# A change to a kernel

A Trainium2 kernel in raw Bass. Each change is traced through the code before it is run; then its result is given, and at the end why.

## The inputs

From the reference program:

~~~python
D_MODEL = 1024
BATCH = 1
SEQ = 512
DEPTH = 4
CHUNK = 64
N_META = 16
N_MIXERS = 3
N_POOL_LAYERS = (DEPTH + 2) // 3
N_DIFF_LAYERS = (DEPTH + 1) // 3
N_CONV_LAYERS = DEPTH // 3
POOL_WINDOWS = (2, 4, 8, 16)
POOL_GROUP = D_MODEL // len(POOL_WINDOWS)
DA_HEADS = 8
DA_HEAD_DIM = D_MODEL // (2 * DA_HEADS)
Q_BLOCK = 128
REL_BUCKETS = 32
REL_MAX_DIST = 128
CONV_WIDTH = 31
FFN_HIDDEN = ((8 * D_MODEL + 3 * 256 - 1) // (3 * 256)) * 256
RMS_EPS = 1e-6
LN_EPS = 1e-5
SUBLN_EPS = 1e-5
kernel_name = 'hybrid_pool_diffattn_conformer_trunk'
_drawn_inputs = setup_inputs
def setup_inputs(seed: int = 0) -> dict:
    key = jax.random.key(seed)
    ks = jax.random.split(key, 32)
    D, F = D_MODEL, FFN_HIDDEN
    return {
        'x': _normal(ks[0], (BATCH, SEQ, D), 1.0),
        'meta_tokens': _normal(ks[1], (N_META, D), 1.0),
        'norm_mix_g': 1.0 + _normal(ks[2], (DEPTH, D), 0.05),
        'norm_ffn_g': 1.0 + _normal(ks[3], (DEPTH, D), 0.05),
        'final_norm_g': 1.0 + _normal(ks[4], (D,), 0.05),
        'rel_bias_table': _normal(ks[5], (REL_BUCKETS, DA_HEADS), 0.5),
        'pool_w': _normal(ks[6], (N_POOL_LAYERS, len(POOL_WINDOWS), POOL_GROUP, POOL_GROUP), POOL_GROUP ** -0.5),
        'pool_b': _normal(ks[7], (N_POOL_LAYERS, D), 0.02),
        'pool_scale': 0.5 + _normal(ks[8], (N_POOL_LAYERS, D), 0.05),
        'attn_w_qkv': _normal(ks[9], (N_DIFF_LAYERS, D, 3 * D), D ** -0.5),
        'attn_w_o': _normal(ks[10], (N_DIFF_LAYERS, D, D), D ** -0.5),
        'attn_lambda_q1': _normal(ks[11], (N_DIFF_LAYERS, DA_HEAD_DIM), 0.1),
        'attn_lambda_k1': _normal(ks[12], (N_DIFF_LAYERS, DA_HEAD_DIM), 0.1),
        'attn_lambda_q2': _normal(ks[13], (N_DIFF_LAYERS, DA_HEAD_DIM), 0.1),
        'attn_lambda_k2': _normal(ks[14], (N_DIFF_LAYERS, DA_HEAD_DIM), 0.1),
        'attn_subln_g': 1.0 + _normal(ks[15], (N_DIFF_LAYERS, 2 * DA_HEAD_DIM), 0.05),
        'conv_w_in': _normal(ks[16], (N_CONV_LAYERS, D, 2 * D), D ** -0.5),
        'conv_b_in': _normal(ks[17], (N_CONV_LAYERS, 2 * D), 0.02),
        'conv_dw_w': _normal(ks[18], (N_CONV_LAYERS, CONV_WIDTH, D), CONV_WIDTH ** -0.5),
        'conv_dw_b': _normal(ks[19], (N_CONV_LAYERS, D), 0.02),
        'conv_ln_g': 1.0 + _normal(ks[20], (N_CONV_LAYERS, D), 0.05),
        'conv_ln_b': _normal(ks[21], (N_CONV_LAYERS, D), 0.02),
        'conv_w_out': _normal(ks[22], (N_CONV_LAYERS, D, D), D ** -0.5),
        'conv_b_out': _normal(ks[23], (N_CONV_LAYERS, D), 0.02),
        'ffn_w_gate': _normal(ks[24], (DEPTH, D, F), D ** -0.5),
        'ffn_w_up': _normal(ks[25], (DEPTH, D, F), D ** -0.5),
        'ffn_w_down': _normal(ks[26], (DEPTH, F, D), F ** -0.5),
    }
def setup_inputs(seed=0):
    import zlib
    import numpy as np
    out = dict(_drawn_inputs(seed))
    spreads = {}
    factors = {'conv_b_in': 6.062, 'conv_dw_b': 3.624, 'conv_ln_b': 6.416, 'conv_b_out': 4.35}
    for name, (base, spread) in spreads.items():
        noise = np.random.default_rng([zlib.crc32(name.encode()), seed]).standard_normal(out[name].shape)
        drawn = base * np.exp(spread * noise) if base else spread * noise
        out[name] = __import__('jax').numpy.asarray(drawn.astype(out[name].dtype))
    for name, factor in factors.items():
        out[name] = (out[name] * factor).astype(out[name].dtype)
    return out
~~~

## The kernel

This version passes the check below. Parts that the changes do not touch are left out, as marked.

~~~python
import math
from contextlib import ExitStack
import numpy as np
import concourse.bass as bass
from concourse import mybir
F32 = mybir.dt.float32
F32R = mybir.dt.float32r
I32 = mybir.dt.int32
ALU = mybir.AluOpType
ACT = mybir.ActivationFunctionType
ds = bass.ds
P = 128
D = 1024
SEQ = 512
META = 16
TOK = META + SEQ
HALF = TOK // 2
NB = D // P
PAIRS = NB // 2
NF = 2816 // P
HEADS = 8
HEAD_DIM = 64
BUCKETS = 32
MAX_DIST = 128
CHUNK = 64
TAPS = 31
TENSOR_TAPS = 13
UPAD = TAPS - 1
WINDOWS = (2, 4, 8, 16)
PADW = META + TOK
QT = SEQ // P
RMS_EPS, LN_EPS, SUBLN_EPS = 1e-6, 1e-5, 1e-5
LAM_INIT = 0.8 - 0.6 * math.exp(-0.3 * 1)
SLOT = 1024
SLOTS = 4
DOWN_SPLIT = (6, 6, 5, 5)
SPILL = 512 - HALF - META
MASKED = -1e30
LOWEST = -3e38
RSQRT_SEED = 0x5F3759DF
REL0 = -(TOK - 1)
REL_N = P - REL0
REL_PITCH = 656
BIAS0 = META + 3 * P
(ROW_MIX, ROW_FFN, ROW_POOL_B, ROW_POOL_S, ROW_CONV_IN, ROW_DW, ROW_DWB, ROW_LNG, ROW_LNB,
 ROW_CONV_OUT, ROW_SUBLN) = 0, 4, 8, 10, 12, 14, 45, 46, 47, 48, 49
# ... lines 47 to 53 stand in the diff
def t5_bucket(rel):
    half, exact = BUCKETS // 2, BUCKETS // 4
    n = abs(rel)
    if n >= exact:
        ratio = np.log(np.float32(n) / np.float32(exact)) / np.float32(math.log(MAX_DIST / exact))
        n = min(exact + int(np.float32(ratio * np.float32(half - exact))), half - 1)
    return n + (half if rel > 0 else 0)
def bucket_runs():
    runs = []
    for i in range(REL_N):
        b = t5_bucket(REL0 + i)
        if runs and runs[-1][2] == b:
            runs[-1][1] += 1
        else:
            runs.append([i, 1, b])
    return runs
def plan():
    cols, first = [], {}
    def phase(name, sizes):
        first[name] = len(cols)
        cols.extend(sizes)
        assert len(cols) % SLOTS == 0
    for layer in range(4):
        if layer in (0, 3):
            phase(f"pool{layer}", [512] * 4)
        if layer == 1:
            phase("attn", [1024, 1024, 512, 512] * HEADS)
            phase("attn_out", [1024] * NB)
        if layer == 2:
            phase("conv_in", [1024] * (2 * NB))
            phase("conv_out", [1024] * NB)
        phase(f"up{layer}", [1024] * (2 * NF))
        phase(f"down{layer}", [n * P for n in DOWN_SPLIT] * NB)
    return cols, first
class Placer:
    def __init__(self, nc, offset, end):
        self.nc, self.offset, self.end = nc, offset, end
    def __call__(self, name, shape, dt=F32):
        tensor = self.nc.alloc_sbuf_tensor_at(name, shape, dt, offset=self.offset)
        self.offset += -(-4 * int(np.prod(shape[1:])) // 32) * 32
        assert self.offset <= self.end, (name, self.offset - self.end)
        return tensor
class Memory:
    def __init__(self, nc, ctx):
        words = nc.sbuf_bytes_remaining // 4 - 16
        base = -(-nc.sbuf_base // 32) * 32
        end = nc.sbuf_base + 4 * words
        ctx.enter_context(nc.sbuf_tensor("arena", [P, words], F32))
        new = Placer(nc, base, end)
        self.h = new("h", [P, NB * TOK])
        y_at = new.offset
        self.y_hi = new("y_hi", [P, NB * TOK], F32R)
# ... lines 106 to 114 left out
        self.square = new("square", [P, TOK])
# ... lines 116 to 133 left out
        self.x_square = new("x_square", [P, NB * TOK])
# ... lines 135 to 170 left out
        self.o_diag = self.square
# ... lines 172 to 192 left out
        self.cv_square = new("cv_square", [P, NB * TOK])
# ... lines 194 to 206 left out
class Semaphores:
    def __init__(self, sem):
# ... lines 209 to 263 left out
        self.square_ready = sem("square_ready")
# ... lines 265 to 288 left out
def squares_before(r):
    return NB * sum(x in SUMS_OF_PAIRS + SUMS_OF_SQUARES for x in range(r))
# ... lines 291 to 305 left out
def trunk(nc, a, out):
# ... lines 307 to 309 left out
    with ctx:
# ... lines 311 to 318 left out
        def blk(t, d, t0=0, n=TOK):
            return t[:, ds(d * TOK + t0, n)]
# ... lines 321 to 326 left out
        def _(sp):
# ... lines 328 to 331 left out
            for row, name in ((ROW_MIX, "norm_mix_g"), (ROW_FFN, "norm_ffn_g"), (ROW_POOL_B, "pool_b"),
# ... lines 333 to 359 left out
            def load_out(name, w, split, per_round):
                t0 = first[name]
                per = per_round * len(split)
                with sp.Fori(0, NB // per_round) as i:
                    for c in range(per):
                        k0, n = sum(split[:c % len(split)]), split[c % len(split)]
                        free(t0 + c, i, per)
                        load(t0 + c, i, per, columns(w, k0 * P, n * P, i * (per_round * P) + (c // len(split)) * P),
                             0, n * P)
            def load_ffn(layer):
                load_pairs(f"up{layer}", a["ffn_w_gate"][layer], a["ffn_w_up"][layer], NF)
                load_out(f"down{layer}", a["ffn_w_down"][layer], DOWN_SPLIT, 2)
            load_pool("pool0", 0)
            for n, name in enumerate(("attn_lambda_q1", "attn_lambda_k1", "attn_lambda_q2", "attn_lambda_k2")):
                sp.dma_start(m.lam_rows[:, n, :], a[name].to_broadcast([P, HEAD_DIM])).then_inc(s.lam_in, 16)
            with nc.allow_non_contiguous_dma(reason="256 values, once"):
                sp.dma_start(m.table[:, :], a["rel_bias_table"].rearrange("b h -> h b")).then_inc(s.table_in, 16)
            load_ffn(0)
            t0 = first["attn"]
            w = a["attn_w_qkv"][0]
            with sp.Fori(0, HEADS) as i:
                for c, (k0, n, c0) in enumerate(((0, 8, 0), (0, 8, D), (0, 4, 2 * D), (4, 4, 2 * D))):
                    free(t0 + c, i, 4)
                    load(t0 + c, i, 4, columns(w, k0 * P, n * P, i * P + c0), 0, n * P)
            load_out("attn_out", a["attn_w_o"][0], (8,), 4)
            load_ffn(1)
            w = a["conv_w_in"][0]
            load_pairs("conv_in", w[:, 0:D], w[:, D:2 * D], NB)
            load_out("conv_out", a["conv_w_out"][0], (8,), 4)
            load_ffn(2)
            load_pool("pool3", 1)
            load_ffn(3)
            sp.wait_ge(s.tile_used, tiles)
            sp.dma_start(m.gain_rows[:, :], a["final_norm_g"].rearrange("(o n) -> o n", o=1).to_broadcast([P, D]))\
                .then_inc(s.gain_in, 16)
            for i in range(QT):
                sp.wait_ge(s.out_ready, i + 1)
                sp.dma_start(out[0, i * P:(i + 1) * P, :], m.out_rows[:, i, :]).then_inc(s.out_done, 16)
            sp.wait_ge(s.out_done, 16 * QT)
        @block.gpsimd
        def _(pool):
            pool.memset(m.vec_rows[:, :], 0.0).then_inc(s.vec_zeroed, 1)
            pool.memset(m.ident[:, :], 0.0)
            pool.memset(m.ones[:, :], 1.0)
            for t in range(META):
                pool.memset(m.inv_count[:, t:t + 1], 1.0 / (t + 1))
            padded = (m.pool_z, m.pool_s0, m.pool_s1, m.wide_z, m.wide_s0, m.wide_s1)
            for t in padded:
                pool.memset(t[:, :, 0:META], 0.0)
            pool.drain()
            pool.affine_select(out=m.ident[:, :], in_=m.ident[:, :], compare_op=ALU.not_equal, fill=1.0, base=0,
                               pattern=[[-1, P]], channel_multiplier=1).then_inc(s.consts_ready, 1)
            def sum_squares(r, hn):
                wait(pool, s.token_sums, r)
                wait(pool, s.rstd_sums, r)
                pool.memset(m.sumsq[:, :], 0.0)
                pool.drain()
# ... lines 417 to 423 stand in the diff
                        pool.drain()
                        square = m.square[:, :]
                    pool.tensor_tensor(m.sumsq[:, :], m.sumsq[:, :], square, ALU.add).then_inc(s.sumsq_ready, 1)
                    pool.drain()
            def sum_windows(which):
                pool.wait_ge(s.pool_read, 4 * which + 1)
                src = m.wide_z
                for level in range(4):
                    dst = (m.wide_s0, m.wide_s1)[level % 2]
                    back = 1 << level
                    if level > 0:
                        pool.drain()
                    e = pool.tensor_tensor(dst[:, :, META:], src[:, :, META:], src[:, :, META - back:PADW - back],
                                           ALU.add)
                    src = dst
                e.then_inc(s.wide_summed, 1)
            pool.wait_ge(s.table_in, 16)
            pool.memset(m.rel[:, REL_N:], 0.0)
            for i0, n, b in bucket_runs():
                last = pool.tensor_copy(m.rel[:, i0:i0 + n], m.table[:, b:b + 1].to_broadcast([HEADS, n]))
            pool.drain().then_inc(s.rel_ready, 1)
            sum_windows(0)
            sum_squares(R_FFN0, H_POOL0)
            sum_squares(R_ATTN, H_FFN0)
            pool.wait_ge(s.tile_used, first["attn"])
            pool.wait_ge(s.rel_out, 16)
            pool.dma_start(m.bias[:, :].rearrange("p (h n) -> p h n", h=HEADS),
                           bass.AP(rel_dram.tensor, -REL0 - BIAS0, [[REL_PITCH - 1, P], [P * REL_PITCH, HEADS], [1, TOK]]))\
                .then_inc(s.bias_in, 16)
            pool.memset(m.weights_meta[:, :], 0.0)
            pool.memset(m.row_sum[:, :], 1.0)
            pool.wait_ge(s.bias_in, 16)
            for hd in range(HEADS):
                pool.memset(m.bias[0:CHUNK, hd * TOK + BIAS0 + CHUNK:(hd + 1) * TOK], MASKED)
            pool.drain()
            pool.tensor_copy(m.bias_cur[:, :], m.bias[:, 0:TOK]).then_inc(s.bias_cur_ready, 1)
            def row_factors(hd):
                x, r, t = m.o_x[:, :], m.o_r[:, :], m.o_t[:, :]
                pool.wait_ge(s.o_guessed, hd + 1)
                for step in range(3):
                    if step > 0:
                        pool.drain()
                    pool.tensor_tensor(t, r, r, ALU.mult)
                    pool.drain()
                    pool.tensor_tensor(t, t, x, ALU.mult)
                    pool.drain()
                    pool.tensor_scalar(t, t, -0.5, 1.5, ALU.mult, ALU.add)
                    pool.drain()
                    pool.tensor_tensor(r, t, r, ALU.mult)
                pool.drain()
# ... lines 474 to 486 left out
            with pool.Fori(0, NB - 1) as d:
                pool.wait_ge(s.cv_ready, d + 1)
                pool.tensor_tensor(m.cv_sum[:, :], m.cv_sum[:, :], blk(m.cv, d), ALU.add).then_inc(s.cv_summed, 1)
                pool.drain()
            sum_squares(R_FFN2, H_CONV)
# ... lines 492 to 498 left out
            sum_squares(R_FFN3, H_POOL3)
            sum_squares(R_FINAL, H_FFN3)
        @block.tensor
        def _(pe):
# ... lines 503 to 516 left out
            def sum_squares(r, square, between=None):
                nth = SUMS_OF_PAIRS.index(r)
                for j in range(PAIRS):
# ... lines 520 to 522 left out
                    for n, t in enumerate((0, 128, 256, 384, TOK - P)):
                        mm = pe.matmul(ps[:, 7, n * PAIRS + j:n * PAIRS + j + 1], blk(square, 2 * j, t, P),
                                       m.ones[:, 0:1], start=True, stop=True)
                mm.then_inc(s.token_sums, 1)
            def spread_rstd(r):
                pe.wait_ge(s.diag_ready, r + 1)
                for hf in range(2):
                    mm = pe.matmul(ps[:, 6 + hf, 0:HALF], m.ones[:, :], m.square[:, hf * HALF:(hf + 1) * HALF],
                                   start=True, stop=True)
                mm.then_inc(s.rstd_sums, 1)
            def pool_layer(name, which, r, yn, hn):
                pe.wait_ge(s.h_ready, NB * hn)
                if r in SUMS_OF_PAIRS:
                    sum_squares(r, m.x_square)
                else:
                    sum_tokens(r)
                for n, g in enumerate(POOL_ORDER):
# ... lines 540 to 546 left out
                    for mo in range(2):
                        for k in range(2):
                            mm = chunk(4 * (n % 2) + 2 * mo, HALF, t % SLOTS, k * 2 * P + mo * P,
                                       operand(m.y_hi, 2 * g + k, 0, HALF), operand(m.y_lo, 2 * g + k, 0, HALF),
# ... lines 551 to 564 left out
            def pair_layer(name, n, e0, r, yn, hn, t0, half, conv=False):
                tile0 = first[name]
                def head_by_blocks():
                    which = int(r == R_FFN3)
                    pe.wait_ge(s.pool_read, 4 * which + 4)
                    pe.wait_ge(s.lo_ready, tile0 + 2)
                    for k in range(NB):
                        pe.wait_ge(s.y_ready, NB * yn + k + 1)
                        for c in range(2):
                            mm = chunk(2 * c, half, (tile0 + c) % SLOTS, k * P, operand(m.y_hi, k, t0, half),
# ... lines 575 to 578 left out
                def pairs(i, head, pars=range(2)):
                    for par in pars:
# ... lines 581 to 587 left out
                        for c in range(2):
# ... lines 589 to 596 left out
                            for k in range(NB):
                                if head and par == 0 and c == 0:
                                    pe.wait_ge(s.y_ready, NB * yn + k + 1)
                                mm = chunk(base + 2 * c, half, t % SLOTS, k * P, operand(m.y_hi, k, t0, half),
# ... lines 601 to 610 left out
                if r in SUMS_OF_SQUARES:
# ... lines 612 to 619 left out
            def out_layer(name, hn, x_hi, x_lo, split, per_round, ready, ready0, entry, t0=0, half=HALF):
                tile0 = first[name]
                per = per_round * len(split)
                def round_of(i, head):
                    for g in range(per_round):
# ... lines 625 to 627 left out
                        else:
                            pe.wait_ge(s.h_ready, i * per_round + (NB * hn + g - 1))
# ... lines 630 to 641 left out
                with pe.Fori(1, NB // per_round) as i:
                    round_of(i, False)
            def conv_out():
                tile0 = first["conv_out"]
                def part(g, k):
                    mm = chunk(2 * (g % 4), HALF, (tile0 + g) % SLOTS, k * P, operand(m.cv_hi, k, 0, HALF),
                               operand(m.cv_lo, k, 0, HALF), k == 0, k == NB - 1)
                    if k == NB - 1:
                        mm.then_inc(s.tile_used, 1)
                for g in range(4):
                    pe.wait_ge(s.lo_ready, tile0 + g + 1)
                for k in range(NB - 2):
                    pe.wait_ge(s.cv_lo_ready, k + 1)
                    for g in range(4):
                        part(g, k)
                pe.wait_ge(s.cv_lo_ready, NB)
                for g in range(NB):
                    if g >= 4:
                        pe.wait_ge(s.lo_ready, tile0 + g + 1)
                        pe.wait_ge(s.h_ready, NB * H_CONV + g - 3)
                    for k in range(NB - 2 if g < 4 else 0, NB):
                        part(g, k)
# ... lines 664 to 668 left out
            def project(h, par, c, k0, k1):
# ... lines 670 to 678 left out
                for k in range(k0, k1):
# ... lines 680 to 685 left out
                    mm = chunk(proj_banks(par, c), HALF, t % SLOTS, kk * P, operand(m.y_hi, k, 0, HALF),
# ... lines 687 to 864 left out
            ffn(0, R_FFN0, Y_FFN0, H_POOL0)
# ... lines 866 to 874 left out
            def fill(n):
                for _ in range(n):
                    pe.matmul(ps[:, 0, 0:HALF], m.y_hi[:, 0:P], m.y_hi[:, 0:HALF], start=True, stop=True)
# ... lines 878 to 883 left out
            for hf in range(2):
                mm = pe.matmul(ps[:, 4 + hf, 0:HALF], m.ones[:, :], blk(m.cv, NB - 1, hf * HALF, HALF),
# ... lines 886 to 888 left out
            sum_squares(R_LN, m.cv_square, lambda: fill(4))
# ... lines 890 to 892 left out
            conv_out()
            ffn(2, R_FFN2, Y_FFN2, H_CONV)
            pool_layer("pool3", 1, R_POOL3, Y_POOL3, H_POOL3)
            ffn(3, R_FFN3, Y_FFN3, H_POOL3, META, SEQ)
# ... lines 897 to 907 left out
        def ahead(name, n_groups, per_group, rounds):
            t0 = first[name]
            def tiles_of(last, g):
                shift = (rounds - 1) * (n_groups // rounds) * per_group if last else 0
                base = t0 + 2 + g * per_group
                return [(base + c, cols[base + c + shift] if base + c + shift < tiles else 0)
                        for c in range(per_group)]
            return tiles_of
        @block.scalar
        def _(act):
# ... lines 918 to 925 left out
            def y_hi(d, hn, yn, row, t0, n):
                act.wait_ge(s.h_ready, d + (NB * hn + 1))
                act.activation(blk(m.y_hi, d, t0, n), blk(m.h, d, t0, n), ACT.Copy, scale=vec_col(row, d))\
                   .then_inc(s.y_hi_ready, 1)
            def squares(ready, ready0, src, square):
                for d in range(NB):
                    act.wait_ge(ready, ready0 + d + 1)
                    act.activation(blk(square, d), blk(src, d), ACT.Square).then_inc(s.square_ready, 1)
            def rounds(name, groups, per_group, n_rounds, epilogue, peel=False, early=0):
                tiles_of = ahead(name, groups, per_group, n_rounds)
                per_round = groups // n_rounds
                def one(i, last, ahead=0):
                    for g in range(per_round):
                        for t, n in tiles_of(last, g):
                            if not (last and g < early):
                                split_hi(t + ahead, i, per_round * per_group, n)
                        epilogue(i * per_round + g)
                if peel:
                    one(0, False, early)
                if int(peel) < n_rounds - 1:
                    with act.Fori(int(peel), n_rounds - 1) as i:
                        one(i, False)
                one(n_rounds - 1, True)
            def pool_layer(name, hn, yn, row):
# ... lines 950 to 952 left out
                if name == "pool0":
                    act.wait_ge(s.vec_ready, 1)
                    for d in range(NB):
                        y_hi(d, H_IN, Y_POOL0, ROW_MIX + 0, 0, TOK)
                    act.wait_ge(s.rel_ready, 1)
                    act.dma_start(rel_once, m.rel[:, :]).then_inc(s.rel_once_out, 16)
                for g in range(4):
                    for d in (2 * g, 2 * g + 1):
                        y_hi(d, hn, yn, row, 0, TOK)
                        act.activation(blk(m.x_square, d), blk(m.h, d), ACT.Square).then_inc(s.square_ready, 1)
                    if g < 2:
                        split_hi(tile0 + 4 + g, 0, 0, cols[tile0 + 4 + g])
            def ffn(layer, hn, yn, row, t0=0, n=TOK):
                f0 = NF * layer
                def pair(f):
# ... lines 968 to 970 left out
                    act.activation(blk(m.hid_hi, f, t0, n), m.hid[:, 0:n], ACT.Copy).then_inc(s.hid_hi_ready, 1)
                rounds(f"up{layer}", NF, 2, NF // 2, pair)
                rounds(f"down{layer}", NB, 4, NB // 2,
                       lambda d: None if row is None else y_hi(d, hn, yn, row, 0, TOK))
# ... lines 975 to 993 left out
            def copy_rows(h):
# ... lines 995 to 1000 left out
                act.activation(m.o_sq[:, :], m.o_raw[:, :], ACT.Square).then_inc(s.o_squares, 1)
            def o_hi(h):
                act.wait_ge(s.o_normed, h + 1)
                act.activation(blk(m.o_hi, h), m.o_raw[:, :], ACT.Copy).then_inc(s.o_hi_ready, 1)
# ... lines 1005 to 1043 left out
                        act.activation(hi[:, :], x[:, :], ACT.Copy).then_inc(s.qk_hi_ready, 1)
                if mid:
                    weights_hi(h, "w2", 2, 2)
                    exponentials(h1, 4)
                if old and not mid:
                    o_hi(h2)
            squares(s.h_ready, 0, m.h, m.x_square)
            for t in range(2):
                split_hi(t, 0, 0, cols[t])
            pool_layer("pool0", H_POOL0, Y_FFN0, ROW_FFN + 0)
            act.wait_ge(s.lam_sums, 1)
            act.activation(m.lam_s[:, 2:4], m.lam_s[:, 0:2], ACT.Exp).then_inc(s.lam_exps, 1)
            act.wait_ge(s.rel_once_out, 16)
            act.dma_start(rel_dram, rel_once.rearrange("h (o n) -> h o n", o=1).to_broadcast([HEADS, P, REL_PITCH]))\
                .then_inc(s.rel_out, 16)
            ffn(0, H_FFN0, Y_ATTN, ROW_MIX + 1)
            attention_step(0, True, False, False)
            attention_step(1, True, True, False)
            attention_step(2, True, True, True)
            with act.Fori(3, HEADS) as h:
                attention_step(h, True, True, True)
            attention_step(HEADS, False, True, True)
            attention_step(HEADS + 1, False, False, True)
            rounds("attn_out", NB, 1, 2, lambda d: y_hi(d, H_ATTN, Y_FFN1, ROW_FFN + 1, 0, TOK), True, 2)
            ffn(1, H_FFN1, Y_CONV, ROW_MIX + 2)
            def conv_gate(c):
                par = conv_parity[0] % 2
                conv_parity[0] += 1
                wait(act, s.conv_done, c - 1)
                for tap in range(TENSOR_TAPS):
                    for dst, w in ((m.tap_hi, m.vec_hi), (m.tap_lo, m.vec_lo)):
                        e = act.activation(dst[:, par, tap, :], m.ident[:, :], ACT.Copy,
                                           scale=w[:, ds(c * ROWS + (ROW_DW + tap), 1)].bitcast(F32))
                e.then_inc(s.taps_ready, 1)
                act.wait_ge(s.pairs_read, c + (2 * NF + 1))
                act.activation(m.cv_sig[:, :], m.cv_gate[:, :], ACT.Sigmoid, bias=vec_col(ROW_CONV_IN + 1, c))\
                   .then_inc(s.sig_ready, 1)
                act.wait_ge(s.u_ready, c + 1)
                act.activation(m.u_hi[:, par, :], m.cv_u[:, :], ACT.Copy).then_inc(s.u_hi_ready, 1)
            conv_parity = [0]
            act.wait_ge(s.tile_used, first["conv_in"])
            act.activation(m.vec_hi[:, :], m.vec[:, :], ACT.Copy).then_inc(s.vec_hi_ready, 1)
            act.wait_ge(s.vec_lo_ready, 1)
            rounds("conv_in", NB, 2, NB // 2, conv_gate, True)
            squares(s.cv_centred, 0, m.cv, m.cv_square)
            for g in (2, 3):
                split_hi(first["conv_out"] + g, 0, 0, SLOT)
            for c in range(NB):
                act.wait_ge(s.cv_scaled, c + 1)
                act.activation(blk(m.cv, c), blk(m.cv, c), ACT.Silu, scale=vec_col(ROW_LNG, c),
# ... lines 1094 to 1100 stand in the diff
        @block.vector
        def _(dve):
            def split_lo(t, i, per, n):
                if n == 0:
                    return
                slot = t % SLOTS
                dve.wait_ge(s.hi_ready, i * per + (t + 1))
                dve.tensor_tensor(m.w_lo[:, slot, 0:n], m.w_raw[:, slot, 0:n],
                                  m.w_hi[:, slot, 0:n].bitcast(F32), ALU.subtract).then_inc(s.lo_ready, 1)
            def y_lo(d, yn, row, t0, n):
                dve.wait_ge(s.y_hi_ready, d + (NB * yn + 1))
                dve.scalar_tensor_tensor(out=blk(m.y_lo, d, t0, n), in0=blk(m.h, d, t0, n), scalar=vec_col(row, d),
                                         in1=blk(m.y_hi, d, t0, n).bitcast(F32), op0=ALU.mult, op1=ALU.subtract)\
                   .then_inc(s.y_ready, 1)
            def rsqrt(x, r, n):
                t = m.tok_t[:, 0:n]
                dve.drain()
                dve.tensor_scalar(m.tok_i[:, 0:n], x.bitcast(I32), 1, None, ALU.logical_shift_right)
                dve.drain()
                dve.tensor_scalar(r.bitcast(I32), m.tok_i[:, 0:n], -1, RSQRT_SEED, ALU.mult, ALU.add)
                for _ in range(3):
                    dve.drain()
                    dve.scalar_tensor_tensor(out=t, in0=r, scalar=-0.5, in1=r, op0=ALU.mult, op1=ALU.mult)
                    dve.drain()
                    dve.tensor_tensor(t, t, x, ALU.mult)
                    dve.drain()
                    dve.scalar_tensor_tensor(out=r, in0=t, scalar=1.5, in1=r, op0=ALU.add, op1=ALU.mult)
                dve.drain()
            def add_squares(r, j, square):
                dve.wait_ge(s.square_ready, squares_before(r) + 2 * j + 2)
                a, b = blk(square, 2 * j), blk(square, 2 * j + 1)
                dve.tensor_tensor(a, a, b, ALU.add).then_inc(s.square_pairs, 1)
            def rstd_of(r, eps, n=5, spread=True):
                dve.wait_ge(s.token_sums, r + 1)
                sums = ps[:, 7, 0:n]
                if r in SUMS_OF_PAIRS:
                    sums = m.tok_x[:, 0:n]
                    dve.tensor_reduce(out=sums, in_=ps[:, 7, 0:n * PAIRS].rearrange("p (n j) -> p n j", j=PAIRS),
                                      axis=mybir.AxisListType.X, op=ALU.add)
                    dve.drain()
                e = dve.tensor_scalar(m.tok_x[:, 0:n], sums, 1.0 / D, eps, ALU.mult, ALU.add)
                if not spread:
                    e.then_inc(s.rstd_ready, 1)
                rsqrt(m.tok_x[:, 0:n], m.tok_r[:, 0:n], n)
                if not spread:
                    return
                for i in range(QT):
                    dve.tensor_scalar(m.square[:, i * P:(i + 1) * P], m.ident[:, :], m.tok_r[:, i:i + 1], None,
                                      ALU.mult)
                dve.tensor_scalar(m.square[:, QT * P:TOK], m.ident[:, P - META:P], m.tok_r[:, QT:QT + 1], None,
                                  ALU.mult).then_inc(s.diag_ready, 1)
# ... lines 1152 to 1162 stand in the diff
                        if head and g == 0 and before:
                            before()
                        epilogue(i * per_round + g)
                begin = 0
                if before or early:
                    one(0, False, True)
                    begin = 1
                if begin < n_rounds - 1:
                    with dve.Fori(begin, n_rounds - 1) as i:
                        one(i, False)
                one(n_rounds - 1, True)
            def pool_layer(name, which, r, yn, row):
                tile0 = first[name]
                def read_product(n, z):
                    dve.wait_ge(s.tile_used, tile0 + n + 1)
                    for b in range(2):
                        e = dve.scalar_tensor_tensor(out=halves(z[:, b, META:]), in0=banks(4 * (n % 2) + 2 * b, HALF),
                                                     scalar=vec_col(ROW_POOL_S + which, 2 * POOL_ORDER[n] + b),
                                                     in1=halves(m.rstd[:, :]), op0=ALU.mult, op1=ALU.mult)
                    e.then_inc(s.pool_read, 1)
                def sum_windows(g):
                    src = m.pool_z
                    for level in range(g + 1):
                        dst = (m.pool_s0, m.pool_s1)[level % 2]
                        back = 1 << level
                        dve.drain()
                        dve.tensor_tensor(dst[:, :, META:], src[:, :, META:], src[:, :, META - back:PADW - back],
                                          ALU.add)
                        src = dst
                    return src
                def residual(g, z, sums):
                    win = WINDOWS[g]
                    short = slice(META, META + win - 1)
                    dve.drain()
                    dve.scalar_tensor_tensor(out=m.pooled[:, :, win - 1:], in0=sums[:, :, META + win - 1:],
                                             scalar=1.0 / win, in1=z[:, :, META + win - 1:],
                                             op0=ALU.mult, op1=ALU.subtract)
                    for b in range(2):
                        dve.tensor_tensor(sums[:, b, short], sums[:, b, short], m.inv_count[:, 0:win - 1], ALU.mult)
                    dve.drain()
                    dve.tensor_tensor(m.pooled[:, :, 0:win - 1], sums[:, :, short], z[:, :, short], ALU.subtract)
                    dve.drain()
                    for b in range(2):
                        d = 2 * g + b
                        dve.scalar_tensor_tensor(out=blk(m.h, d), in0=m.pooled[:, b, :],
                                                 scalar=m.pool_bs[:, which, d:d + 1], in1=blk(m.h, d),
                                                 op0=ALU.add, op1=ALU.add).then_inc(s.h_ready, 1)
                for c in (2, 3):
                    split_lo(tile0 + c, 0, 0, cols[tile0 + c])
                if name == "pool0":
                    for d in range(NB):
                        y_lo(d, Y_POOL0, ROW_MIX + 0, 0, TOK)
                rstd_of(r, RMS_EPS)
                read_product(0, m.wide_z)
                for n in range(1, 4):
                    g = POOL_ORDER[n]
                    read_product(n, m.pool_z)
                    sums = sum_windows(g)
                    if g > 0:
                        for d in (2 * g - 2, 2 * g - 1):
                            y_lo(d, yn, row, 0, TOK)
                        split_lo(tile0 + 3 + g, 0, 0, cols[tile0 + 3 + g])
                    residual(g, m.pool_z, sums)
                dve.wait_ge(s.wide_summed, which + 1)
                residual(3, m.wide_z, m.wide_s1)
                for d in range(NB - 4, NB):
                    y_lo(d, yn, row, 0, TOK)
            def out_rounds(name, per_group, n_rounds, half, t0, bank_bias, yn, row, sets=(0, 4), early=0):
                def add(d):
                    t = first[name]
                    dve.wait_ge(s.tile_used, d * per_group + (t + per_group))
                    base = sets[parity[0] % len(sets)]
                    parity[0] += 1
                    hd = halves(blk(m.h, d, t0, SEQ if half == SEQ else 2 * half), half)
                    if bank_bias is None:
                        e = dve.tensor_tensor(hd, banks(base, half), hd, ALU.add)
                    else:
# ... lines 1240 to 1249 stand in the diff
                def pair(f):
                    base = 4 * (parity[0] % 2)
                    parity[0] += 1
                    r2 = halves(m.rstd[:, t0:t0 + n], half)
                    dve.wait_ge(s.tile_used, f * 2 + (first[f"up{layer}"] + 2))
                    dve.tensor_tensor(halves(m.gate[:, 0:n], half), banks(base, half), r2, ALU.mult)\
                       .then_inc(s.gate_ready, 1)
                    dve.tensor_tensor(halves(m.up[:, 0:n], half), banks(base + 2, half), r2, ALU.mult)\
                       .then_inc(s.pairs_read, 1)
                    dve.wait_ge(s.pairs_read, f + (e0 + 1))
                    dve.wait_ge(s.silu_ready, f + (f0 + 1))
                    dve.tensor_tensor(m.hid[:, 0:n], m.silu[:, 0:n], m.up[:, 0:n], ALU.mult).then_inc(s.hid_ready, 1)
                    dve.wait_ge(s.hid_hi_ready, f + (f0 + 1))
                    dve.tensor_tensor(blk(m.hid_lo, f, t0, n), m.hid[:, 0:n], blk(m.hid_hi, f, t0, n).bitcast(F32),
                                      ALU.subtract).then_inc(s.hidden_ready, 1)
                rounds(f"up{layer}", NF, 2, NF // 2, pair, lambda: rstd_of(r, RMS_EPS))
                out_rounds(f"down{layer}", 4, NB // 2, half, t0, None, yn, row)
            def row_maxima(h, par, j):
                rows = P if j < QT else META
                keys = META + (j + 1) * P if j < QT else META
                col = BIAS0 - META - j * P if j < QT else BIAS0
                dve.drain()
                dve.wait_ge(s.scores_done, h * 5 + (j + 1))
                if j == 0:
                    dve.wait_ge(s.bias_cur_ready, h + 1)
                dve.memset(m.tok_t[:, 7:8], 0.0)
                for part, k0, k1 in score_parts(j):
                    top = (m.row_max, m.row_max1)[part]
                    for c in range(2):
                        bank = (4, proj_banks(par, 1))[part] + c
                        dve.tensor_tensor_reduce(out=m.scores[0:rows, c, k0:k1],
                                                 in0=ps[0:rows, bank, part * HALF:part * HALF + k1 - k0],
                                                 in1=m.bias_cur[0:rows, col + k0:col + k1], scale=1.0,
                                                 scalar=m.row_max[0:rows, c:c + 1] if part else LOWEST,
                                                 op0=ALU.add, op1=ALU.max, accum_out=top[0:rows, c:c + 1])
                    dve.drain()
                dve.tensor_scalar(m.neg_max[0:rows, :], top[0:rows, :], -1.0, None, ALU.mult)\
                   .then_inc(s.scores_read, 1)
            def combine(h, j):
                rows = P if j < QT else META
                keys = META + (j + 1) * P if j < QT else META
                w = (m.weights0, m.weights1)[j % 2] if j < QT else m.weights_meta
                dve.wait_ge(s.exps_ready, h * 5 + (j + 1))
                dve.reciprocal(m.row_ratio[0:rows, :], m.row_sum[0:rows, 5 + j:6 + j])
                dve.drain()
                dve.tensor_scalar(m.row_ratio[0:rows, :], m.row_ratio[0:rows, :], m.row_sum[0:rows, j:j + 1],
                                  m.neg_lam[0:rows, 0:1], ALU.mult, ALU.mult)
                dve.drain()
                dve.scalar_tensor_tensor(out=w[0:rows, 0:keys], in0=m.scores[0:rows, 1, 0:keys],
                                         scalar=m.row_ratio[0:rows, 0:1], in1=m.scores[0:rows, 0, 0:keys],
                                         op0=ALU.mult, op1=ALU.add).then_inc(s.weights_ready, 1)
# ... lines 1301 to 1317 left out
            def guess_factors(h, step):
                dve.wait_ge(s.turned, turn_number(step, "sums") + 1)
                dve.scalar_tensor_tensor(out=m.o_x[:, :], in0=ps[:, 6, 0:QT + 1], scalar=1.0 / P,
                                         in1=m.row_eps[:, :], op0=ALU.mult, op1=ALU.add).then_inc(s.turned_lo, 1)
# ... lines 1322 to 1324 left out
                dve.tensor_scalar(m.o_r[:, :].bitcast(I32), m.o_i[:, :], -1, RSQRT_SEED, ALU.mult, ALU.add)\
# ... lines 1326 to 1334 left out
            def o_lo(h):
                dve.wait_ge(s.o_hi_ready, h + 1)
                dve.tensor_tensor(blk(m.o_lo, h), m.o_raw[:, :], blk(m.o_hi, h).bitcast(F32), ALU.subtract)\
# ... lines 1338 to 1408 left out
            for d in range(NB):
                dve.wait_ge(s.rows_turned, d + 2)
                dve.tensor_copy(blk(m.h, d, META, SEQ), ps[:, d % 6, :]).then_inc(s.h_ready, 1)
                if d >= 3 and d % 2 == 1:
                    add_squares(R_POOL0, d // 2 - 1, m.x_square)
            add_squares(R_POOL0, PAIRS - 1, m.x_square)
# ... lines 1415 to 1423 left out
            for n in range(2):
                dve.drain()
                e = dve.tensor_tensor_reduce(out=m.lam_prod[:, :], in0=m.lam_rows[:, 2 * n, :],
                                             in1=m.lam_rows[:, 2 * n + 1, :], scale=1.0, scalar=0.0, op0=ALU.mult,
                                             op1=ALU.add, accum_out=m.lam_s[:, n:n + 1])
            e.then_inc(s.lam_sums, 1)
            dve.tensor_scalar(m.sub_gain[:, :], vec_col(ROW_SUBLN, 0), 1.0 - LAM_INIT, None, ALU.mult)
            pool_layer("pool0", 0, R_POOL0, Y_FFN0, ROW_FFN + 0)
            dve.wait_ge(s.lam_exps, 1)
            dve.scalar_tensor_tensor(out=m.neg_lam[:, :], in0=m.lam_s[:, 3:4], scalar=-LAM_INIT,
                                     in1=m.lam_s[:, 2:3], op0=ALU.add, op1=ALU.subtract)
            ffn(0, R_FFN0, Y_ATTN, ROW_MIX + 1)
# ... lines 1436 to 1444 left out
            out_rounds("attn_out", 1, 2, HALF, 0, None, Y_FFN1, ROW_FFN + 1, (0, 2, 4, 6), 2)
# ... lines 1446 to 1450 left out
            def add_products(c, par):
                dve.wait_ge(s.conv_done, c + 1)
                dve.tensor_tensor(halves(blk(m.cv, c)), banks(4 * par + 2, HALF), halves(blk(m.cv, c)), ALU.add)\
                   .then_inc(s.cv_ready, 1)
            def conv_block(c):
# ... lines 1456 to 1465 left out
                dve.scalar_tensor_tensor(out=m.cv_u[:, UPAD:], in0=m.cv_a[:, :], scalar=vec_col(ROW_CONV_IN, c),
                                         in1=m.cv_sig[:, :], op0=ALU.add, op1=ALU.mult).then_inc(s.u_ready, 1)
                dve.drain()
                sums = (blk(m.cv, c), m.cv_odd[:, :])
                for n, tap in enumerate(range(TENSOR_TAPS, TAPS)):
                    u = m.cv_u[:, tap:tap + TOK]
                    if n == 0:
                        dve.tensor_scalar(sums[0], u, vec_col(ROW_DW + tap, c), vec_col(ROW_DWB, c), ALU.mult, ALU.add)
                    elif n == 1:
                        dve.tensor_scalar(sums[1], u, vec_col(ROW_DW + tap, c), None, ALU.mult)
                    else:
                        if n % 2 == 0:
                            dve.drain()
                        dve.scalar_tensor_tensor(out=sums[n % 2], in0=u, scalar=vec_col(ROW_DW + tap, c),
                                                 in1=sums[n % 2], op0=ALU.mult, op1=ALU.add)
# ... lines 1481 to 1487 left out
                dve.tensor_tensor(sums[0], sums[0], sums[1], ALU.add)
# ... lines 1489 to 1491 left out
            rounds("conv_in", NB, 2, NB // 2, conv_block, conv_start)
# ... lines 1493 to 1497 left out
            for c in range(NB):
                dve.tensor_tensor(blk(m.cv, c), blk(m.cv, c), m.cv_mean[:, :], ALU.subtract)\
                   .then_inc(s.cv_centred, 1)
                if c >= 3 and c % 2 == 1:
                    add_squares(R_LN, c // 2 - 1, m.cv_square)
            add_squares(R_LN, PAIRS - 1, m.cv_square)
            for g in (2, 3):
                split_lo(first["conv_out"] + g, 0, 0, SLOT)
            rstd_of(R_LN, LN_EPS)
            def cv_lo(c):
                dve.wait_ge(s.cv_hi_ready, c + 1)
                dve.tensor_tensor(blk(m.cv_lo, c), blk(m.cv, c), blk(m.cv_hi, c).bitcast(F32), ALU.subtract)\
                   .then_inc(s.cv_lo_ready, 1)
            for c in range(NB):
                dve.tensor_tensor(blk(m.cv, c), blk(m.cv, c), m.rstd[:, :], ALU.mult).then_inc(s.cv_scaled, 1)
# ... lines 1513 to 1516 left out
            out_rounds("conv_out", 1, 2, HALF, 0, ROW_CONV_OUT, Y_FFN2, ROW_FFN + 2, (0, 2, 4, 6), 2)
            ffn(2, R_FFN2, Y_POOL3, ROW_MIX + 3)
            dve.wait_ge(s.pool_ready, 1)
            pool_layer("pool3", 1, R_POOL3, Y_FFN3, ROW_FFN + 3)
            ffn(3, R_FFN3, None, None, META, SEQ)
# ... lines 1522 to 1545 left out
~~~

## The check

Each version is built for the chip and then run in the instruction-level simulator with its race detector on. The run must end, and the outputs must be finite and agree with the reference within bounds. A version can fail by a data race, a semaphore race, a deadlock, NaN or inf, wrong values, a read of memory that it has not written, or a refusal by the build. The simulator fills memory that was never written with NaN and refuses most reads of bytes that still belong to an earlier tile.

## Change 1, to the kernel above

~~~diff
--- before.py
+++ after.py
@@ -47,7 +47,7 @@
 ROWS = 64
 (R_POOL0, R_FFN0, R_ATTN, R_FFN1, R_CONV, R_LN, R_FFN2, R_POOL3, R_FFN3, R_FINAL) = range(10)
 SUMS_OF_PAIRS = (R_POOL0, R_LN)
-SUMS_OF_SQUARES = (R_FFN0, R_FFN3)
+SUMS_OF_SQUARES = (R_FFN0, R_FFN2, R_FFN3)
 (H_IN, H_POOL0, H_FFN0, H_ATTN, H_FFN1, H_CONV, H_FFN2, H_POOL3, H_FFN3) = range(9)
 (Y_POOL0, Y_FFN0, Y_ATTN, Y_FFN1, Y_CONV, Y_FFN2, Y_POOL3, Y_FFN3) = range(8)
 POOL_ORDER = (3, 0, 1, 2)
@@ -417,7 +417,7 @@
                 with pool.Fori(0, NB) as d:
                     if r in SUMS_OF_SQUARES:
                         pool.wait_ge(s.square_ready, d + (squares_before(r) + 1))
-                        square = blk(m.x_square, d)
+                        square = blk(m.cv_square if r == R_FFN2 else m.x_square, d)
                     else:
                         pool.wait_ge(s.h_ready, d + (NB * hn + 1))
                         pool.tensor_tensor(m.square[:, :], blk(m.h, d), blk(m.h, d), ALU.mult)
@@ -1094,7 +1094,10 @@
                                bias=vec_col(ROW_LNB, c)).then_inc(s.cv_silu_ready, 1)
                 act.wait_ge(s.cv_silu_ready, c + 1)
                 act.activation(blk(m.cv_hi, c), blk(m.cv, c), ACT.Copy).then_inc(s.cv_hi_ready, 1)
-            rounds("conv_out", NB, 1, 2, lambda d: y_hi(d, H_CONV, Y_FFN2, ROW_FFN + 2, 0, TOK), True, 2)
+            def conv_out(d):
+                y_hi(d, H_CONV, Y_FFN2, ROW_FFN + 2, 0, TOK)
+                act.activation(blk(m.cv_square, d), blk(m.h, d), ACT.Square).then_inc(s.square_ready, 1)
+            rounds("conv_out", NB, 1, 2, conv_out, True, 2)
             ffn(2, H_FFN2, Y_POOL3, ROW_MIX + 3)
             pool_layer("pool3", H_POOL3, Y_FFN3, ROW_FFN + 3)
             ffn(3, None, None, None, META, SEQ)
@@ -1152,11 +1155,13 @@
                 dve.wait_ge(s.rstd_sums, r + 1)
                 dve.tensor_copy(halves(m.rstd[:, :]), banks(6, HALF)).then_inc(s.rstd_ready, 1)
                 dve.drain()
-            def rounds(name, groups, per_group, n_rounds, epilogue, before=None, early=0):
+            def rounds(name, groups, per_group, n_rounds, epilogue, before=None, early=0, first_part=None):
                 tiles_of = ahead(name, groups, per_group, n_rounds)
                 per_round = groups // n_rounds
                 def one(i, last, head=False):
                     for g in range(per_round):
+                        if first_part:
+                            first_part(i * per_round + g)
                         for t, n in tiles_of(last, g):
                             if not (last and g < early):
                                 split_lo(t + (early if head else 0), i, per_round * per_group, n)
@@ -1240,10 +1245,11 @@
                         e = dve.scalar_tensor_tensor(out=hd, in0=banks(base, half), scalar=vec_col(bank_bias, d),
                                                      in1=hd, op0=ALU.add, op1=ALU.add)
                     e.then_inc(s.h_ready, 1)
+                def low(d):
                     if row is not None:
                         y_lo(d, yn, row, 0, TOK)
                 parity = [0]
-                rounds(name, NB, per_group, n_rounds, add, None, early)
+                rounds(name, NB, per_group, n_rounds, low, None, early, add)
             def ffn(layer, r, yn, row, t0=0, half=HALF):
                 f0, e0, n = NF * layer, NF * layer + (NB if layer >= 2 else 0), SEQ if half == SEQ else 2 * half
                 parity = [0]
~~~

### Trace

1. The hunks, in order.
 - `SUMS_OF_SQUARES` gains `R_FFN2`. This changes `squares_before`, the pool engine's branch in `sum_squares`, and `if r in SUMS_OF_SQUARES:` in the PE's `pair_layer`.
 - The pool engine's `sum_squares` reads `m.cv_square` for `R_FFN2` and `m.x_square` otherwise.
 - The scalar engine's conv_out epilogue becomes `conv_out(d)`: `y_hi`, then a Square of `m.h` block d into `m.cv_square`, incrementing `square_ready`.
 - The vector `rounds` gains `first_part`, called before the `split_lo` loop of each group.
 - In `out_rounds`, `add` is cut in two: `add` (PSUM read, `h_ready`) and `low` (`y_lo`). The call becomes `rounds(name, NB, per_group, n_rounds, low, None, early, add)`.

2. Does `square_ready` still count correctly? The scalar engine's order is `squares(s.h_ready, ...)` 1..8 for R_POOL0, pool0 9..16 for R_FFN0, `cv_square` 17..24 for R_LN, the new squares 25..32, pool3 33..40. `squares_before(R_FFN2)` counts ranks 0, 1 and 5, giving 24, so the pool engine's first wait is for 25 and its last for 32. `squares_before(R_FFN3)` is now 32, so its waits are 33..40. The counts agree.

3. Who writes `cv_square` before the pool engine reads it? The new activation writes block d, and `square_ready` at 24 + d + 1 follows that write. Its earlier users are the R_LN squares, the vector `add_squares(R_LN, ...)` and the PE's `sum_squares(R_LN, m.cv_square, ...)`. Overwriting block 0 comes after `y_hi(0)` waited for `h_ready`, which add(0) raises. Add(0) waits for conv_out's `tile_used`, and the PE issues conv_out after that sum. In addition, conv_out needs `cv_lo`, which follows `rstd_of(R_LN)`, which waits for `token_sums`. The old reads are therefore closed. The operands are fp32 SBUF to SBUF on the scalar engine, which is legal.

4. What does the PE do for R_FFN2 now? `head_by_blocks` has `which = int(r == R_FFN3)`, so it waits for `pool_read` 4, met long ago, then for `lo_ready` at up2 + 2, and writes from `chunk(2 * c, ...)`, banks 0 to 3. Could those still be unread by the vector engine's add(4) and add(5), whose sets are 0 and 2? Tile up2+1 is split in conv_out's last round at g = 3: base t0 + 2 + 3, i × per = 4, giving t0 + 9 = up2 + 1. With the new order add(7) is issued before that split, so the vector queue has passed add(4) and add(5). The Trainium skill's tensor engine and PSUM pages describe the vector queue as strict FIFO, and the matmul waits for the later instruction's increment. Banks 0 to 3 raise no fault here. Lines 612 to 619 are left out.

5. Does moving `add` before the splits hold for conv_out and attn_out? There `per_group` is 1, `n_rounds` 2, `early` 2. Tiles t0..t0+3 are split before round 0. Head g = 0: add(0) waits for `tile_used` t0 + 1, which needs no tile past t0+3, all already split; then tile t0+4 is split. Middle: add(4) waits for t0 + 5, needing tile t0+4, split at head g = 0. Last: add(7) waits for t0 + 8, needing tile t0+7, split at head g = 3. These two layers advance. For conv_out the printed PE code waits `lo_ready` t0 + g + 1, which agrees.

6. Does it hold for the down layers? They use the same function: `out_rounds(f"down{layer}", 4, NB // 2, half, t0, None, yn, row)`, so `per_group` is 4, `n_rounds` 4, `per_round` 2, `early` 0. The first of them is down0. With `before` None and `early` 0, `begin` is 0 and the first trip is `one(i, False)` inside the Fori, i = 0, g = 0.

7. Which tiles of down0 are already split at that moment? The up0 rounds have 22 groups, `per_group` 2, `n_rounds` 11. In the last round the shift is 10 × 2 × 2 = 40, and the last tile is t0 + 2 + 2 + 1 + 40 = t0 + 45, where up0 has 44 tiles. So up0 splits exactly down0+0 and down0+1, and `lo_ready` stands at down0 + 2. The tiles of down0 itself start with `base = t0 + 2 + g * per_group`: for g = 0 they are down0+2, +3, +4, +5.

8. What does the vector engine now do first? `first_part(0)` is add(0): `dve.wait_ge(s.tile_used, d * per_group + (t + per_group))`, which with d = 0 is `tile_used` >= down0 + 4. Output block 0 takes four tiles, `[n * P for n in DOWN_SPLIT] * NB`, so this wait needs the PE to finish tiles down0+0..3. Down0+2 and down0+3 have no low half yet. Their only writer is `split_lo`, which stands behind add(0) on the same queue. Before the change, splits +2..+5 preceded add(0), and this is how the wait was met.

9. Could the PE finish tiles +2 and +3 without the split? Lines 630 to 641 of `out_layer` are left out. Every printed user of a tile, `conv_out` and `head_by_blocks`, waits for `lo_ready` beyond that tile before the chunk. A chunk reading `w_lo` without the split would use an old tile's low half, and the earlier code orders its products with the split by `lo_ready`. No other increment of `tile_used` is printed outside the matmuls. So the PE stops waiting for `lo_ready` down0 + 3, and the vector engine stops waiting for `tile_used` down0 + 4.

10. Could another engine break this? The scalar engine can split high halves +2 and +3, whose slots (2 and 3) were freed by up0's tiles, but it cannot raise `lo_ready`. Its split of +4 needs slot 0 freed by down0+0. Sync only loads. The pool engine touches neither semaphore. The cycle is closed: vector on PE, PE on vector.

11. Ranking. The pool0 and up0 layers run before this and are unchanged in the vector `rounds`, since `first_part` is None for up0. The cycle at down0's first group exists on every schedule, and the new square path of conv_out lies three layers later and is never reached. The forecast is a hang in the first feed-forward layer's down projection, with no output written.

Verdict before the run: it deadlocks (chance of passing: 3 in 100).

### Result

The version deadlocked.

~~~text
DeadlockException: Deadlock detected!
simulate(): machine quiescent with 5 timeline(s) still parked — deadlock:
  Core 0: DVE waits for PE, PE waits for DVE.
  The program has branches, so an instruction said to be still to come may never run.
  Core 0: DVE is stuck at I-13249 (FusedRegOps, just before kernel.py:1243): tile_used (Sem118) is 50 and must be >= 52. PE I-1924 (Matmult, kernel.py:507) would add 1, but comes 30 instructions after I-1890, where PE is stuck; 129 more instructions would add to it.
  Core 0: PE is stuck at I-1890 (EventSemaphore, just before kernel.py:507): lo_ready (Sem117) is 50 and must be >= 51. DVE I-10341 (TensorTensor, kernel.py:1111) would add 1, but comes 3 instructions after I-13249, where DVE is stuck; 153 more instructions would add to it.
  Core 0: ACT is stuck at I-13160 (FusedRegOps, just before kernel.py:928): h_ready (Sem119) is 16 and must be >= 17. DVE I-10329 (TensorTensor, kernel.py:1243) would add 1, but comes 1 instruction after I-13249, where DVE is stuck; 39 more instructions would add to it.
  Core 0: PL is stuck at I-13106 (FusedRegOps, just before kernel.py:423): h_ready (Sem119) is 16 and must be >= 17. DVE I-10329 (TensorTensor, kernel.py:1243) would add 1, but comes 1 instruction after I-13249, where DVE is stuck; 39 more instructions would add to it.
  Core 0: SP is stuck at I-13045 (FusedRegOps, just before kernel.py:343): lo_ready (Sem117) is 50 and must be >= 51. DVE I-10341 (TensorTensor, kernel.py:1111) would add 1, but comes 3 instructions after I-13249, where DVE is stuck; 153 more instructions would add to it.
~~~

## Trying a fix

Steps 6 to 9 found this: DVE's add(0) waits for tile_used 52 and stands at 50, before the split that raises lo_ready past 50, where PE waits for 51. The repair puts add after the splits where one block takes four tiles.

~~~diff
--- before.py
+++ after.py
@@ -1250,5 +1250,11 @@
                         y_lo(d, yn, row, 0, TOK)
                 parity = [0]
-                rounds(name, NB, per_group, n_rounds, low, None, early, add)
+                def add_low(d):
+                    add(d)
+                    low(d)
+                if per_group == 1:
+                    rounds(name, NB, per_group, n_rounds, low, None, early, add)
+                else:
+                    rounds(name, NB, per_group, n_rounds, add_low, None, early)
             def ffn(layer, r, yn, row, t0=0, half=HALF):
                 f0, e0, n = NF * layer, NF * layer + (NB if layer >= 2 else 0), SEQ if half == SEQ else 2 * half
~~~

All four down layers regain the order of the passing kernel: four splits, then `add`, then `y_lo` where `row` is not None. `attn_out` and `conv_out` keep `add` first, with their first four tiles split beforehand. The added risk is what the hang hid: the R_FFN2 squares and `head_by_blocks` now run. Their counts and printed orderings hold, but the placement of `cv_square` and lines 612 to 619 are not printed, so a second fault remains possible. Chance of passing: 84 in 100.

The patched version passed the check.

The pass confirms that the cycle is gone and that the R_FFN2 squares run within the check; the patched version was not run on a chip. The patch cures the fault and gives up `add` first in the down layers. The same choice could be made inside `rounds`. The forecast's "four splits" is false for down3's last group, which has two tiles left; its first four tiles "split beforehand" rests on left-out lines for `attn_out`.

## Why change 1 failed

An in-order queue must not wait for something that depends on a later instruction of that same queue. The rule comes from the code, and the runs bear it out. Before the change, the split loop in `rounds` preceded `add`, which protected the down layers. A chip would hang too (not run): the Trainium skill's page on debugging hangs lists unsatisfiable semaphore waits as a cause.

The trace in hindsight. The forecast was right. Step 8 decided it, on step 7's count of two tiles split ahead.

Step 10 is false in "The pool engine touches neither semaphore": it waits with `pool.wait_ge(s.tile_used, first["attn"])`, though no printed line of it increments either. "Sync only loads" is false too: the sync engine also stores the output, though no printed line of it increments either semaphore. Step 11 is false in "three layers later": down0 is in layer 0 and conv_out in layer 2, two layers later.

Step 9 is false in "Every printed user of a tile": `pool_layer`, `pairs` and `project` also have printed `chunk` calls, and their waits stand in left-out lines. It inferred the PE's wait for down0, whose lines are left out too; the message settles it. Step 5's early splits for attn_out also rest on left-out lines. Apart from step 2's first sixteen squares and the `pool_read` count of 4 in step 4, what steps 2 to 5 describe was not reached in the failing run; the patched version keeps that path and passed.

To carry over. When a wait moves ahead of work on the same in-order queue, count for every caller of the shared helper which increments the wait needs and whether any depends on the work now behind it. Here callers with `early` 2 and one tile per group advance, while down layers with `early` 0 and four tiles per group do not.
